# Reordering the block products of the FFN down projection, and moving the residual scaling of three output quarters to another product

A Trainium2 kernel in Tile, reviewed for correctness before it was run.

## The reference

~~~python
import jax
import jax.numpy as jnp
from jax import lax
import numpy as np
D_MODEL = 1024
BATCH = 1
SEQ = 256
DEPTH = 1
HGRN_HEADS = 8
HGRN_DK = D_MODEL // HGRN_HEADS
HGRN_DV = D_MODEL // HGRN_HEADS
HGRN_CHUNK = 64
MOBA_HEADS = 8
MOBA_HD = D_MODEL // MOBA_HEADS
MOBA_BLOCK = 256
MOBA_TOPK = 3
MOBA_QCHUNK = 16
ROPE_THETA = 10000.0
D_FF = ((8 * D_MODEL + 3 * 256 - 1) // (3 * 256)) * 256
N_PROJ = 2 * HGRN_HEADS * HGRN_DK + 2 * HGRN_HEADS * HGRN_DV + 3 * MOBA_HEADS * MOBA_HD + 2 * D_MODEL
DN_ALPHA = (2.0 * DEPTH) ** 0.25
DN_BETA = (8.0 * DEPTH) ** -0.25
LN_EPS = 1e-5
RMS_EPS = 1e-6
kernel_name = 'hybrid_hgrn2_moba_deepnorm'
def layer_norm(x, w, b):
    xf = x.astype(jnp.float32)
    mu = jnp.mean(xf, axis=-1, keepdims=True)
    var = jnp.mean(jnp.square(xf - mu), axis=-1, keepdims=True)
    y = (xf - mu) * lax.rsqrt(var + LN_EPS) * w.astype(jnp.float32) + b.astype(jnp.float32)
    return y.astype(x.dtype)
def rms_norm(x, w):
    xf = x.astype(jnp.float32)
    y = xf * lax.rsqrt(jnp.mean(jnp.square(xf), axis=-1, keepdims=True) + RMS_EPS)
    return y * w.astype(jnp.float32)
def apply_rope(t):
    S, hd = t.shape[1], t.shape[-1]
    half = hd // 2
    inv_freq = ROPE_THETA ** (-jnp.arange(half, dtype=jnp.float32) / half)
    ang = jnp.arange(S, dtype=jnp.float32)[:, None] * inv_freq[None, :]
    cos = jnp.cos(ang)[None, :, None, :]
    sin = jnp.sin(ang)[None, :, None, :]
    tf = t.astype(jnp.float32)
    t1, t2 = tf[..., :half], tf[..., half:]
    return jnp.concatenate([t1 * cos - t2 * sin, t2 * cos + t1 * sin], axis=-1).astype(t.dtype)
def hgrn2_mixer(q, f_logit, inp, lb):
    B, S, H, dk = q.shape
    dv = inp.shape[-1]
    C = HGRN_CHUNK
    nc = S // C
    lb = lb.reshape(H, dk)
    z = f_logit.astype(jnp.float32)
    log_f = jnp.logaddexp(jnp.log(lb), jnp.log1p(-lb) + jax.nn.log_sigmoid(z))
    k = (1.0 - lb) * jax.nn.sigmoid(-z)
    qf = jax.nn.silu(q.astype(jnp.float32))
    v = inp.astype(jnp.float32)
    def to_chunks(t):
        return t.reshape(B, nc, C, H, t.shape[-1]).transpose(1, 0, 3, 2, 4)
    causal = jnp.tril(jnp.ones((C, C), dtype=bool))[:, :, None]
    def step(state, xs):
        qc, kc, vc, lfc = xs
        G = jnp.cumsum(lfc, axis=2)
        diff = G[:, :, :, None, :] - G[:, :, None, :, :]
        decay = jnp.exp(jnp.where(causal, diff, -jnp.inf))
        scores = jnp.einsum('bhtsd,bhtd,bhsd->bhts', decay, qc, kc)
        o = jnp.einsum('bhts,bhsv->bhtv', scores, vc) + jnp.einsum('bhtd,bhdv->bhtv', qc * jnp.exp(G), state)
        g_last = G[:, :, -1, :]
        new_state = jnp.exp(g_last)[..., None] * state + jnp.einsum(
            'bhsd,bhsv->bhdv', kc * jnp.exp(g_last[:, :, None, :] - G), vc)
        return new_state, o
    s0 = jnp.zeros((B, H, dk, dv), jnp.float32)
    _, o = lax.scan(step, s0, (to_chunks(qf), to_chunks(k), to_chunks(v), to_chunks(log_f)))
    return o.transpose(1, 0, 3, 2, 4).reshape(B, S, H, dv)
def moba_attention(q, k, v):
    B, S, H, hd = q.shape
    BLK = MOBA_BLOCK
    QC = MOBA_QCHUNK
    nb = -(-S // BLK)
    Sp = nb * BLK
    nq = S // QC
    topk = min(MOBA_TOPK, nb)
    scale = hd ** -0.5
    qh = q.transpose(0, 2, 1, 3)
    pad = ((0, 0), (0, 0), (0, Sp - S), (0, 0))
    kb = jnp.pad(k.transpose(0, 2, 1, 3), pad).reshape(B, H, nb, BLK, hd)
    vb = jnp.pad(v.transpose(0, 2, 1, 3), pad).reshape(B, H, nb, BLK, hd)
    k_mean = jnp.mean(kb.astype(jnp.float32), axis=3)
    gate = jnp.einsum('bhsd,bhnd->bhsn', qh.astype(jnp.float32), k_mean)
    own = jnp.arange(S) // BLK
    past = jnp.arange(nb)[None, :] < own[:, None]
    gate = jnp.where(past, gate, -jnp.inf)
    _, sel = lax.top_k(gate, topk)
    q_ch = qh.reshape(B, H, nq, QC, hd).transpose(2, 0, 1, 3, 4)
    sel_ch = sel.reshape(B, H, nq, QC, topk).transpose(2, 0, 1, 3, 4)
    gather = jax.vmap(jax.vmap(lambda blocks, ix: blocks[ix]))
    def attend(args):
        ci, qc, sc = args
        start = ci * QC
        qpos = start + jnp.arange(QC)
        ob = start // BLK
        kpos = ob * BLK + jnp.arange(BLK)
        k_own = lax.dynamic_index_in_dim(kb, ob, axis=2, keepdims=False)
        v_own = lax.dynamic_index_in_dim(vb, ob, axis=2, keepdims=False)
        k_sel = gather(kb, sc)
        v_sel = gather(vb, sc)
        s_sel = jnp.einsum('bhqd,bhqnkd->bhqnk', qc, k_sel).astype(jnp.float32) * scale
        valid = sc < (qpos // BLK)[:, None]
        s_sel = jnp.where(valid[..., None], s_sel, -jnp.inf).reshape(B, H, QC, topk * BLK)
        s_own = jnp.einsum('bhqd,bhkd->bhqk', qc, k_own).astype(jnp.float32) * scale
        s_own = jnp.where(kpos[None, :] <= qpos[:, None], s_own, -jnp.inf)
        p = jax.nn.softmax(jnp.concatenate([s_sel, s_own], axis=-1), axis=-1).astype(qc.dtype)
        p_sel = p[..., :topk * BLK].reshape(B, H, QC, topk, BLK)
        p_own = p[..., topk * BLK:]
        return (jnp.einsum('bhqnk,bhqnkd->bhqd', p_sel, v_sel)
                + jnp.einsum('bhqk,bhkd->bhqd', p_own, v_own))
    o = lax.map(attend, (jnp.arange(nq), q_ch, sel_ch))
    return o.transpose(1, 0, 3, 2, 4).reshape(B, S, H, hd)
def hybrid_layer(x, w_in, lb, hgrn_norm_w, w_branch_a, w_branch_b, b_gate, w_out,
                 ln1_w, ln1_b, w_ffn_in, w_ffn_down, ln2_w, ln2_b):
    B, S, D = x.shape
    proj = jnp.einsum('bsd,dn->bsn', x, w_in)
    sizes = (HGRN_HEADS * HGRN_DK, HGRN_HEADS * HGRN_DK, HGRN_HEADS * HGRN_DV, HGRN_HEADS * HGRN_DV,
             MOBA_HEADS * MOBA_HD, MOBA_HEADS * MOBA_HD, MOBA_HEADS * MOBA_HD, 2 * D_MODEL)
    offsets = np.cumsum(sizes)[:-1].tolist()
    hq, hf, hi, hg, mq, mk, mv, gate_logits = jnp.split(proj, offsets, axis=-1)
    o_a = hgrn2_mixer(hq.reshape(B, S, HGRN_HEADS, HGRN_DK), hf.reshape(B, S, HGRN_HEADS, HGRN_DK),
                      hi.reshape(B, S, HGRN_HEADS, HGRN_DV), lb)
    y_a = rms_norm(o_a, hgrn_norm_w.reshape(HGRN_HEADS, HGRN_DV)) * jax.nn.silu(
        hg.reshape(B, S, HGRN_HEADS, HGRN_DV).astype(jnp.float32))
    y_a = y_a.reshape(B, S, HGRN_HEADS * HGRN_DV).astype(x.dtype)
    q_b = apply_rope(mq.reshape(B, S, MOBA_HEADS, MOBA_HD))
    k_b = apply_rope(mk.reshape(B, S, MOBA_HEADS, MOBA_HD))
    y_b = moba_attention(q_b, k_b, mv.reshape(B, S, MOBA_HEADS, MOBA_HD)).reshape(B, S, MOBA_HEADS * MOBA_HD)
    z_a = jnp.einsum('bsc,cd->bsd', y_a, w_branch_a)
    z_b = jnp.einsum('bsc,cd->bsd', y_b, w_branch_b)
    g_a, g_b = jnp.split(jax.nn.sigmoid(gate_logits + b_gate), 2, axis=-1)
    mixed = jnp.einsum('bsc,cd->bsd', g_a * z_a + g_b * z_b, w_out)
    x = layer_norm(DN_ALPHA * x + mixed, ln1_w, ln1_b)
    h = jnp.einsum('bsd,df->bsf', x, w_ffn_in)
    h_gate, h_up = jnp.split(h, 2, axis=-1)
    y = jnp.einsum('bsf,fd->bsd', jax.nn.silu(h_gate) * h_up, w_ffn_down)
    return layer_norm(DN_ALPHA * x + y, ln2_w, ln2_b)
def setup_inputs(seed: int = 0) -> dict:
    key = jax.random.key(seed)
    ks = jax.random.split(key, 16)
    def nrm(k, shape, scale):
        return jax.random.normal(k, shape, jnp.float32) * scale
    d_a = HGRN_HEADS * HGRN_DV
    d_b = MOBA_HEADS * MOBA_HD
    return {
        'x': nrm(ks[0], (BATCH, SEQ, D_MODEL), 1.0),
        'w_in': nrm(ks[1], (DEPTH, D_MODEL, N_PROJ), D_MODEL ** -0.5),
        'lb_logits': nrm(ks[2], (DEPTH + 1, HGRN_HEADS * HGRN_DK), 0.1),
        'hgrn_norm_w': 1.0 + nrm(ks[3], (DEPTH, d_a), 0.02),
        'w_branch_a': nrm(ks[4], (DEPTH, d_a, D_MODEL), d_a ** -0.5),
        'w_branch_b': nrm(ks[5], (DEPTH, d_b, D_MODEL), d_b ** -0.5),
        'b_gate': nrm(ks[6], (DEPTH, 2 * D_MODEL), 0.1),
        'w_out': nrm(ks[7], (DEPTH, D_MODEL, D_MODEL), D_MODEL ** -0.5 * DN_BETA),
        'ln1_w': 1.0 + nrm(ks[8], (DEPTH, D_MODEL), 0.02),
        'ln1_b': nrm(ks[9], (DEPTH, D_MODEL), 0.02),
        'w_ffn_in': nrm(ks[10], (DEPTH, D_MODEL, 2 * D_FF), D_MODEL ** -0.5),
        'w_ffn_down': nrm(ks[11], (DEPTH, D_FF, D_MODEL), D_FF ** -0.5 * DN_BETA),
        'ln2_w': 1.0 + nrm(ks[12], (DEPTH, D_MODEL), 0.02),
        'ln2_b': nrm(ks[13], (DEPTH, D_MODEL), 0.02),
    }
def reference(x, w_in, lb_logits, hgrn_norm_w, w_branch_a, w_branch_b, b_gate, w_out,
              ln1_w, ln1_b, w_ffn_in, w_ffn_down, ln2_w, ln2_b):
    lower_bounds = jnp.cumsum(jax.nn.softmax(lb_logits.astype(jnp.float32), axis=0), axis=0)
    h = x
    for l in range(DEPTH):
        h = hybrid_layer(h, w_in[l], lower_bounds[l], hgrn_norm_w[l], w_branch_a[l], w_branch_b[l],
                         b_gate[l], w_out[l], ln1_w[l], ln1_b[l], w_ffn_in[l], w_ffn_down[l],
                         ln2_w[l], ln2_b[l])
    return h
_drawn_inputs = setup_inputs
def setup_inputs(seed=0):
    import zlib
    import numpy as np
    out = dict(_drawn_inputs(seed))
    spreads = {}
    factors = {'lb_logits': 8.0,
     'hgrn_norm_w': 24.97,
     'b_gate': 7.994,
     'ln1_w': 2.88,
     'ln1_b': 2.726,
     'ln2_w': 24.012,
     'ln2_b': 22.881,
     'w_branch_b': 3.19}
    for name, (base, spread) in spreads.items():
        noise = np.random.default_rng([zlib.crc32(name.encode()), seed]).standard_normal(out[name].shape)
        drawn = base * np.exp(spread * noise) if base else spread * noise
        out[name] = jnp.asarray(drawn.astype(out[name].dtype))
    for name, factor in factors.items():
        out[name] = (out[name] * factor).astype(out[name].dtype)
    return out
~~~

## The kernel before

This version passed the check below.

Parts that the change does not touch are left out, as marked.

~~~python
import math
from contextlib import ExitStack
import numpy as np
import concourse.bass as bass
import concourse.tile as tile
from concourse import mybir
from concourse._compat import with_exitstack
F32 = mybir.dt.float32
F32R = mybir.dt.float32r
U32 = mybir.dt.uint32
AF = mybir.ActivationFunctionType
ALU = mybir.AluOpType
PSUM = bass.MemoryType.PSUM
P = 128
T = 256
NT = T // P
D = 1024
KC = D // P
H = 8
FF = 2816
NF = FF // P
LEVELS = 7
ALPHA = 2.0 ** 0.25
LN_EPS = 1e-5
RMS_EPS = 1e-6
SCALE = P ** -0.5
NEG = -1e30
LOOKAHEAD = 3
GATES = (0, 1, 2, 3, )
PROJECTIONS = (0, 1, 2, 3, )
FIRST = ((768, 512), (768, 512), (1280,))
WARM = 10
EARLY = 4
HOLD_IN = 2
KQ = 8
KW = 16
PRODUCTS = (11, "u1", "u2", "u3", 22, "u4", 21)
GATE_PRODUCTS = (11, "u1", "u3", "u2", 21, 22, "u4")
GATES_BEHIND = (0, 2, 4, 5)
DOWN_ORDER = (0, 1, 3, 4, "a", 2, 6, "b", "c", 5)
SUMS_WITH = (2, 3, 4, 5, 6, 7, 8, 9, 10, 11, 12, 13, 14, 15, 23, 26,
             38, 39, 40, 41, 56, 57, 58, 59, 60, 61, 62, 63)
SUMS = (("u3", 12), ("u1", 11), ("u2", 11), ("u3", 22, "add"), ("u1", 12, "add"),
        ("u2", "u3", "add"), ("u4", 21), ("u4", "u2", "add"))
C_COS = 0
C_SIN = C_COS + T
C_CAUSAL = C_SIN + T
C_MASK = C_CAUSAL + 3 * P
C_END = C_MASK + LEVELS * P
ORDER = np.concatenate([np.arange(P), np.arange(T - 1, P - 1, -1)])
def shape_constants():
    c = np.zeros((P, C_END), np.float32)
    i = np.arange(P)
    c[:, C_CAUSAL:C_CAUSAL + P] = np.where(i[None, :] <= i[:, None], 0.0, NEG)
    c[:, C_CAUSAL + 2 * P:C_MASK] = np.where(i[None, :] >= i[:, None], 0.0, NEG)
    half = P // 2
    inv = np.float32(10000.0) ** (-np.arange(half, dtype=np.float32) / np.float32(half))
    ang = np.arange(T, dtype=np.float32)[:, None] * inv.astype(np.float32)[None, :]
    cos = np.cos(ang.astype(np.float64)).astype(np.float32)[ORDER].T
    sin = np.sin(ang.astype(np.float64)).astype(np.float32)[ORDER].T
    c[:, C_COS:C_COS + T] = np.concatenate([cos, cos], 0)
    c[:, C_SIN:C_SIN + T] = np.concatenate([-sin, sin], 0)
    for l in range(LEVELS):
        n = 2 ** l
        b, r = i >> (l + 1), (i >> l) & 1
        m = (b[:, None, None, None] == np.arange(64 // n)[None, None, :, None]) & \
            (r[:, None, None, None] == np.arange(2)[None, :, None, None]) & np.ones((1, 1, 1, n), bool)
        c[:, C_MASK + l * P:C_MASK + (l + 1) * P] = m.reshape(P, P)
    return np.concatenate([np.eye(P, dtype=np.float32), c], 1)
def plan():
    blocks, steps = [], []
    def block(*key):
        if key not in blocks:
            blocks.append(key)
        return blocks.index(key)
    def add(w, k0, kn, c0, n, held=False):
        steps.append((block(w, k0, kn, c0 if isinstance(c0, tuple) else (c0,), n), kn, held))
    def quarter(w, k0, c0, b):
        if isinstance(b, str):
            return w, k0, c0, b
        i, j = divmod(b, 10)
        return block(w, k0 + (i - 1) * KQ // 2, KQ // 2, (c0 + (j - 1) * 512,), 512)
    def summed(*groups, ops=SUMS):
        return [(quarter(*g, op[0]), quarter(*g, op[1]), len(op) == 3) for op in ops for g in groups]
    def feat(w, c0, n):
        for c in range(c0, c0 + n, 256):
            add(w, 0, 8, c, 256)
    def tok(w, c0, n):
        for c in range(c0, c0 + n, 512):
            add(w, 0, 4, c, 512)
            add(w, 4, 4, c, 512)
    feat("w_in", 0, 1024)
    tok("w_in", 2048, 1024)
    feat("w_in", 8192, 1024)
    for n, b in enumerate(GATE_PRODUCTS):
        steps.append((quarter("w_in", 0, 3072, b), KQ // 2, False))
        if n in GATES_BEHIND:
            feat("w_in", 7168 + 256 * GATES_BEHIND.index(n), 256)
    for n, b in enumerate(GATE_PRODUCTS):
        steps.append((quarter("w_in", 0, 6144, b), KQ // 2, False))
        if n in GATES_BEHIND:
            i, c = divmod(GATES_BEHIND.index(n), 2)
            feat("w_in", 5120 - 1024 * i + 256 * c, 256)
    for c in range(512, 1024, 256):
        feat("w_in", 5120 + c, 256)
        feat("w_in", 4096 + c, 256)
    feat("w_branch_a", 0, 1024)
    feat("w_branch_b", 0, 1024)
    for k in range(0, KC, 2):
        add("w_out", k, 2, 0, 1024)
    for j in range(0, EARLY, 2):
        for k in range(0, KC, 4):
            add("w_ffn_in", k, 4, (j * P, FF + j * P), 256, j < HOLD_IN)
    for j in range(EARLY, NF, 2):
        add("w_ffn_in", 0, 8, j * P, 256)
        add("w_ffn_in", 0, 8, FF + j * P, 256)
    for n in DOWN_ORDER:
        if isinstance(n, str):
            add("w_ffn_down", KW + 2 * "abc".index(n), 2, 0, 1024)
            continue
        for k in range(0, KW, KQ):
            b = PRODUCTS[n]
            steps.append((quarter("w_ffn_down", k, 0, "u2" if b == "u4" else b), KQ // 2, {21: ("keep", k), "u4": ("onto", k)}.get(b, False)))
    sums = summed(("w_in", 0, 3072)) + summed(("w_in", 0, 6144)) + summed(*(("w_ffn_down", k, 0) for k in range(0, KW, KQ)), ops=SUMS[:-2])
    return blocks, steps, sums
@with_exitstack
def hybrid_layer_kernel(ctx: ExitStack, tc, x, xw, vecs, wts, ln1_w, ln1_b, ln2_w, ln2_b, consts, out):
    nc = tc.nc
    pool = lambda name, bufs, **kw: ctx.enter_context(tc.tile_pool(name=name, bufs=bufs, **kw))
    cp = pool("cp", 1)
    wraw = pool("wraw", 3)
    whi = pool("whi", 4)
    wlo = pool("wlo", 4)
    big = pool("big", 12)
    sm = pool("sm", 2)
    scan = ExitStack()
    klp = scan.enter_context(tc.tile_pool(name="klp", bufs=1))
    hd2 = scan.enter_context(tc.tile_pool(name="hd2", bufs=2))
    mm = pool("mm", 4, space=PSUM)
    aux = pool("aux", 4, space=PSUM)
    def slot(name, dt=F32):
        return big.tile([P, 2048], dt, tag="s8", name=name)
    def r32(ap):
        return ap.bitcast(F32)
    class Pair:
        def __init__(self, name):
            self.parts = [slot(f"{name}{i}", F32R).rearrange("p (k u t) -> p k u t", k=KC // 2, u=2)
                          for i in range(2)]
        def __getitem__(self, key):
            u, ks, ts = key
            if isinstance(ks, int):
                i, ks = divmod(ks, KC // 2)
            else:
                i, k0 = divmod(ks.start, KC // 2)
                ks = slice(k0, k0 + ks.stop - ks.start)
            return self.parts[i][:, ks, u, ts]
        def both(self, k):
            i, k = divmod(k, KC // 2)
            return self.parts[i][:, k, :, :]
    class Part:
        def __init__(self, pair, u):
            self.pair, self.u = pair, u
        def __getitem__(self, key):
            return self.pair[self.u, key[1], key[2]]
    _, loads, sums = plan()
    mixed_weights = {}
    def source(at):
        if not isinstance(at, tuple):
            return wts[at]
        if at not in mixed_weights:
            mixed_weights[at] = tc.dram_tile([P, 2048], F32, name=f"{at[3]}_{at[2]}_{at[1]}")
        return mixed_weights[at]
    ready = []
    state = {"next": 0}
    def split(dst_h, dst_l, src):
        nc.scalar.copy(dst_h, src)
        nc.vector.tensor_sub(dst_l, src, r32(dst_h))
    def ks_of(pieces):
        at = np.cumsum((0,) + tuple(pieces))
        return [slice(int(a), int(b)) for a, b in zip(at[:-1], at[1:])]
    def stage(pieces=None, eng=nc.vector):
        i = state["next"]
        if i >= len(loads):
            return
        state["next"] += 1
        at, k, held = loads[i]
        src = source(at).rearrange("p (k c) -> p k c", k=k)
        view = lambda z: z.rearrange("p (k c) -> p k c", k=k)
        place = held if isinstance(held, tuple) else (None, None)
        home, tag = (late, "late") if state.get("four") and i % 4 == 0 or place == ("keep", 0) else (wraw, "raw")
        if place[0] == "onto":
            raw = state.pop(place)
        elif place == ("keep", KQ):
            raw = view(slot(f"raw{i}"))
        else:
            raw = view(home.tile([P, 2048], F32, tag=tag, name=f"raw{i}"))
        if place[0] == "keep":
            state["onto", place[1]] = raw
        if held is True:
            h, l = view(slot(f"wh{i}", F32R)), view(slot(f"wl{i}", F32R))
        else:
            h = view(whi.tile([P, 2048], F32R, tag="h", name=f"wh{i}"))
            l = view(wlo.tile([P, 2048], F32R, tag="l", name=f"wl{i}"))
        for ks in ks_of(pieces or (k,)):
            if place[0] == "onto":
                load = nc.gpsimd.dma_start(raw[:, ks, :], src[:, ks, :], accum_op=ALU.add, max_dma_last_dim=2048)
            else:
                load = nc.sync.dma_start(raw[:, ks, :], src[:, ks, :])
            if i < EARLY:
                tc.keep_in_program_order(load)
            nc.scalar.copy(h[:, ks, :], raw[:, ks, :])
            yield
            eng.tensor_sub(l[:, ks, :], raw[:, ks, :], r32(h[:, ks, :]))
            yield
        ready.append((h, l))
        for _ in range(SUMS_WITH.count(i)):
            sum_weights(r32(l[:, 0, 0:1]))
    mark = cp.tile([P, 1], F32, tag="mark", name="mark")
    ticks = cp.tile([P, len(sums)], F32, tag="ticks", name="ticks")
    def sum_weights(behind):
        n = len(SUMS_WITH) - len(sums)
        dst, src, add = sums.pop(0)
        tick = ticks[:, n:n + 1]
        nc.vector.tensor_copy(tick, behind)
        tc.keep_in_program_order(nc.gpsimd.tensor_tensor(mark, tick, tick, op=ALU.add))
        more = dict(accum_op=ALU.add, max_dma_last_dim=2048) if add else {}
        tc.keep_in_program_order(nc.gpsimd.dma_start(source(dst), source(src), **more))
    def fetch(ahead=LOOKAHEAD):
# ... lines 229 to 237 left out
    vec = cp.tile([P, 5 * H], F32, tag="vec", name="vec")
    ident = cp.tile([P, P], F32, tag="ident", name="ident")
    cst = klp.tile([P, C_END], F32, tag="cst", name="cst")
# ... lines 241 to 244 left out
    ones = klp.tile([P, P], F32R, tag="ones", name="ones")
    half = cp.tile([P, 4], F32, tag="half", name="half")
    nw = vec[:, 16:24]
    bg = vec[:, 24:40]
    lb = cp.tile([P, 2 * H], F32, tag="lb", name="lb")
    def lower_bounds():
        lbm = cp.tile([P, 4 * H], F32, tag="lbm", name="lbm")
# ... lines 252 to 254 left out
        lbe = cp.tile([P, 4 * H], F32, tag="lbe", name="lbe")
# ... lines 256 to 258 left out
        nc.vector.tensor_mul(lb[:, 0:H], lbe[:, 0:H], lbe[:, 3 * H:4 * H])
        nc.vector.tensor_scalar(lb[:, H:2 * H], lb[:, 0:H], -1.0, 1.0, op0=ALU.mult, op1=ALU.add)
    def feat_pair(name, ah=None, al=None, p=mm):
        ah, al = (xTh, xTl) if ah is None else (ah, al)
        wh, wl = fetch()
        ps = p.tile([P, 2, T], F32, tag="mm" if p is mm else "aux", name=name)
# ... lines 265 to 267 left out
    def wide_pair(name, p, tag, a, ahead=LOOKAHEAD):
        wh, wl = fetch(ahead)
        pss = []
        for f in range(2):
            ps = p.tile([P, 2, T], F32, tag=tag, name=f"{name}{f}")
# ... lines 273 to 306 left out
    def first_k(k, pieces):
        raw = slot(f"first{k}")
        if k % 2 == 0:
            first[:] = [p.tile([P, 2048], F32R, tag=t, name=f"w{t}f{k}") for p, t in ((whi, "h"), (wlo, "l"))]
# ... lines 311 to 333 left out
    def tok_chunk(name, evac):
        pss = [mm.tile([P, 512], F32, tag="mm", name=f"{name}_{t}") for t in range(NT)]
# ... lines 336 to 350 left out
    def forget(h, ps):
        nc.scalar.activation(Kt[:, :, h, :], by_half(ps), AF.Sigmoid, scale=-1.0)
        nc.scalar.activation(Fg[:, :, h, :], by_half(ps), AF.Sigmoid)
        nc.vector.tensor_scalar(Fg[:, :, h, :], Fg[:, :, h, :], lb[:, H + h:H + h + 1], lb[:, h:h + 1],
                                op0=ALU.mult, op1=ALU.add)
    ET = mybir.EngineType
    with tc.manual_schedule(engines={ET.PE, ET.DVE, ET.Activation}):
        act = cp.tile([P, 2], F32, tag="act", name="act")
# ... lines 359 to 361 left out
        warm = aux.tile([P, P], F32, tag="aux", name="warm")
# ... lines 363 to 366 left out
        hf = [p.tile([P, T], F32, tag=t, name=f"hf{f}") for f, (p, t) in enumerate([(mm, "mm")] * 4 + [(aux, "aux")] * 4)]
# ... lines 368 to 375 left out
    for j in range(4):
# ... lines 377 to 380 left out
        sg = hd2.tile([P, 2, T], F32, tag="sg", bufs=3, name=f"sgq{j}")
# ... lines 382 to 399 left out
    def fold(dst, src, tmp):
        lo, hi = slice(0, P // 2), slice(P // 2, P)
        nc.scalar.copy(tmp[lo], src[hi])
        nc.vector.tensor_add(src[lo], src[lo], tmp[lo])
        nc.scalar.copy(dst[lo], src[lo])
        nc.vector.tensor_sub(dst[hi], src[lo], r32(dst[lo]))
    def hgrn_steps():
        Qt, SD = halves(slot("Qt")), halves(slot("SD"))
# ... lines 408 to 412 left out
        for g in range(4):
            ps = aux.tile([P, 4, P], F32, tag="aux", name=f"sd{g}")
# ... lines 415 to 417 left out
            nc.vector.tensor_tensor(SD[:, g // 2, 4 * (g % 2):4 * (g % 2) + 4, :], ps,
                                    ident[:, None, :].to_broadcast([P, 4, P]), op=ALU.mult)
        yield
        Tt = slot("Tt")
        tot, size = Fg, NT * H * P
        off = 0
        for l in range(LEVELS):
            n = 2 ** l
            nb = 64 // n
            KL = klp.tile([P, H, P], F32, tag="kl", name=f"kl{l}")
# ... lines 428 to 434 left out
            for g in range(2):
                ps = aux.tile([P, 4, P], F32, tag="aux", name=f"sc{l}_{g}")
# ... lines 437 to 458 left out
        SL = klp.tile([P, H, P], F32, tag="kl", name="SL")
        for g in range(2):
            ps = aux.tile([P, 4, P], F32, tag="aux", name=f"sc7_{g}")
# ... lines 462 to 468 left out
        for g in range(2):
            for u in range(NT):
                ps = aux.tile([P, 4, P], F32, tag="aux", name=f"o{g}{u}")
# ... lines 472 to 477 left out
                sq = hd2.tile([P, 4, P], F32, tag="sg", bufs=3, name=f"sq{g}{u}")
                st = sm.tile([P, 12], F32, tag="ost", name=f"ost{g}{u}")
                for a in range(4):
                    nc.scalar.activation(sq[:, a, :], ps[:, a, :], AF.Square, accum_out=st[:, a:a + 1])
                nc.vector.tensor_scalar(st[:, 4:8], st[:, 0:4], 1.0 / P, RMS_EPS, op0=ALU.mult, op1=ALU.add)
                nc.gpsimd.tensor_tensor(st[:, 8:12], st[:, 4:8], half, op=ALU.pow)
                row = hgs[:, u, g * 512:(g + 1) * 512].rearrange("p (a d) -> p a d", a=4)
# ... lines 485 to 488 left out
            for j in range(2):
                h0 = 4 * g + 2 * j
                pt = aux.tile([P, 2, T], F32, tag="aux", name=f"ot{g}{j}")
# ... lines 492 to 495 left out
                for a in range(2):
# ... lines 497 to 500 left out
                    nc.vector.scalar_tensor_tensor(yl, pt[:, a, :], nw[:, h:h + 1], r32(yh),
                                                   op0=ALU.mult, op1=ALU.subtract)
        yield
    class Steps:
# ... lines 505 to 521 left out
    for c in range(2):
        for _ in tok_chunk(f"hi{c}", lambda t, ps: nc.scalar.copy(hv[:, t, c * 512:(c + 1) * 512], ps)):
            pass
        side.step((1, 0)[c])
    hgs = slot("hgs").rearrange("p (t d) -> p t d", t=NT)
    lo, hi = slice(0, 512), slice(512, D)
    def quad_stage(name, ah, al, sh, sl, dst, final):
        plain = lambda t, k: (ah[:, k:k + KQ // 2, t * P:(t + 1) * P], al[:, k:k + KQ // 2, t * P:(t + 1) * P])
        mixed = lambda i: (sh[:, i], sl[:, i])
        b = [mm.tile([P, 512], F32, tag="mm", name=f"{name}{i}") for i in range(4)]
        p = hd2.tile([P, 512], F32, tag="sg", bufs=3, name=f"{name}p")
# ... lines 533 to 535 left out
        block_product(b[1], *mixed(0), *fetch())
        nc.vector.tensor_sub(dst[:, 0, hi], b[1], p)
        block_product(b[2], *mixed(1), *fetch())
        nc.scalar.copy(dst[:, 1, hi], b[2])
        yield
        block_product(b[3], *mixed(2), *fetch())
        nc.vector.tensor_sub(dst[:, 1, lo], p, b[3])
        nc.vector.tensor_sub(dst[:, 1, hi], b[3], dst[:, 1, hi])
        block_product(b[0], *plain(0, 4), *fetch(), first=False)
        final(dst[:, 0, lo], b[0])
        nc.vector.tensor_add(dst[:, 1, hi], dst[:, 1, hi], dst[:, 0, hi])
        final(dst[:, 1, hi])
        yield
        block_product(b[3], *mixed(3), *fetch(), first=False)
        nc.vector.tensor_add(dst[:, 0, hi], dst[:, 0, hi], b[3])
        final(dst[:, 0, hi])
        yield
        block_product(b[2], *plain(1, 4), *fetch(), first=False)
        nc.vector.tensor_add(dst[:, 1, lo], dst[:, 1, lo], b[2])
        final(dst[:, 1, lo])
    def plain_copy(z, src=None):
        if src is not None:
# ... lines 558 to 578 left out
    for t in range(NT):
        for ns in (lo, hi):
            nc.scalar.activation(hgs[:, t, ns], hgs[:, t, ns], AF.Silu)
    qT = slot("qT").rearrange("p (h t) -> p h t", h=H)
    kT = slot("kT").rearrange("p (h t) -> p h t", h=H)
# ... lines 584 to 586 left out
    def rope_pair(nm, dst, j, p=mm):
# ... lines 588 to 590 left out
        tmp = hd2.tile([P, 2, T], F32, tag="sg", bufs=3, name=f"rt{nm}{j}")
# ... lines 592 to 594 left out
        if nm == "q":
            nc.vector.scalar_tensor_tensor(dst[:, hs, :], ps, scale, bc(cos), op0=ALU.mult, op1=ALU.mult)
        else:
            nc.vector.tensor_mul(dst[:, hs, :], ps, bc(cos))
# ... lines 599 to 601 left out
    def spared(i):
        if not spares:
            spares.append(klp.tile([P, 2, 3 * P], F32, tag="kl", name="ms"))
        return spares[0][:, i, :]
    def moba_head(h):
        ps = mm.tile([P, 3 * P], F32, tag="mm", name=f"s{h}")
        nc.tensor.matmul(ps[:, 0:P], qT[:, h, 0:P], kT[:, h, 0:P], start=True, stop=True)
        nc.tensor.matmul(ps[:, P:3 * P], qT[:, h, P:T], kT[:, h, :], start=True, stop=True)
        s = hd2.tile([P, 3 * P], F32, tag="ms", name=f"ms{h}") if h % 4 < 2 else spared(h % 4 - 2)
        st = sm.tile([P, 8], F32, tag="st", bufs=4, name=f"st{h}")
        nc.vector.tensor_tensor(s, ps, causal, op=ALU.add)
        nc.vector.tensor_reduce(st[:, 2:3], s[:, 0:P], axis=mybir.AxisListType.X, op=ALU.max, negate=True)
        nc.vector.tensor_reduce(st[:, 3:4], s[:, P:3 * P], axis=mybir.AxisListType.X, op=ALU.max, negate=True)
# ... lines 615 to 621 left out
        pt = aux.tile([P, 3 * P], F32, tag="aux", name=f"pt{h}")
        for b in range(3):
            nc.tensor.transpose(pt[:, b * P:(b + 1) * P], p[:, b * P:(b + 1) * P], ident)
        pT = hd2.tile([P, P], F32, tag="pT", name=f"pT{h}")
        both = hd2.tile([P, 2, T], F32R, tag="sg", bufs=3, name=f"pTp{h}")
# ... lines 627 to 630 left out
        po = aux.tile([P, T], F32, tag="aux", name=f"po{h}")
# ... lines 632 to 659 left out
    for j in range(4):
        side.step()
        cs = slice(2 * j, 2 * j + 2)
        if j in PROJECTIONS:
            z = hd2.tile([P, 2, T], F32, tag="sg", bufs=3, name=f"za{j}s")
# ... lines 665 to 674 left out
    kept = gate.tile([P, 2, 512], F32, tag="kept", name="kept")
# ... lines 676 to 693 left out
    def rows_pass(parts, lhs, t, tiles, ktot, onto=False):
        ts = slice(t * P, (t + 1) * P)
        lh, ll = lhs
        for ps, n0 in parts:
            ns = slice(n0, n0 + ps.shape[1])
            for k0, wh, wl in tiles:
                for k in range(2):
                    kk = k0 + k
                    go = dict(skip_group_check=onto)
                    nc.tensor.matmul(ps, lh(kk)[:, ts], wh[:, k, ns], start=(kk == 0), stop=False, **go)
                    nc.tensor.matmul(ps, lh(kk)[:, ts], wl[:, k, ns], start=False, stop=False, **go)
                    nc.tensor.matmul(ps, ll(kk)[:, ts], wh[:, k, ns], start=False, stop=(kk == ktot - 1), **go)
    def layer_norm(name, t, parts, res, wb, r, store=None, made=()):
        stats = sm.tile([P, len(parts), 6], F32, tag="bst", name=f"{name}s{t}")
        for i, (ps, n0) in enumerate(parts):
            ns = slice(n0, n0 + ps.shape[1])
            if n0 // 512 in made:
                nc.vector.tensor_add(r[:, ns], r[:, ns], ps)
            else:
                nc.vector.scalar_tensor_tensor(r[:, ns], res[:, ns], ALPHA, ps, op0=ALU.mult, op1=ALU.add)
            nc.vector.bn_stats(stats[:, i, :], r[:, ns])
        ag = sm.tile([P, 4], F32, tag="bag", name=f"{name}a{t}")
        nc.vector.bn_aggr(ag[:, 0:2], stats)
        nc.vector.tensor_scalar(ag[:, 2:3], ag[:, 1:2], LN_EPS, None, op0=ALU.add)
        nc.gpsimd.tensor_tensor(ag[:, 3:4], ag[:, 2:3], half[:, 0:1], op=ALU.pow)
        halves = [slice(0, 512), slice(512, D)]
        for ns in halves:
            nc.vector.scalar_tensor_tensor(r[:, ns], r[:, ns], ag[:, 0:1], wb[:, 0, ns],
                                           op0=ALU.subtract, op1=ALU.mult)
        for ns in halves:
            nc.vector.scalar_tensor_tensor(r[:, ns], r[:, ns], ag[:, 3:4], wb[:, 1, ns],
                                           op0=ALU.mult, op1=ALU.add)
            if store is not None:
                nc.sync.dma_start(store[:, ns], r[:, ns])
    def row_parts(name, widths, n0=0):
        parts = []
        for i, (p, w) in enumerate(widths):
            parts.append((p.tile([P, w], F32, tag="aux" if p is aux else "mm", name=f"{name}{i}"), n0))
            n0 += w
        return parts
    xr = slot("xr").rearrange("p (t d) -> p t d", t=NT)
    nc.gpsimd.dma_start(xr, x.rearrange("(t p) d -> p t d", p=P))
    wb1 = bcast("wb1", ln1_w, ln1_b)
    x1 = slot("x1").rearrange("p (t d) -> p t d", t=NT)
    x1p = Pair("x1p")
    ah, al = [], []
    def more_a():
        i = len(ah)
        ah.append(slot(f"ah{i}", F32R).rearrange("p (k t) -> p k t", k=KC))
        al.append(slot(f"al{i}", F32R).rearrange("p (k t) -> p k t", k=KC))
    more_a()
    araw = [slot("araw0").rearrange("p (k t) -> p k t", k=KC)]
    def norm1(t):
        layer_norm("n1", t, pss[t], xr[:, t, :], wb1, x1[:, t, :])
    def norm1_transpose(t):
        ts = slice(t * P, (t + 1) * P)
        for g in range(2):
            ps = mm.tile([P, 4, P], F32, tag="mm", name=f"x1t{t}{g}")
            for a in range(4):
                k = 4 * g + a
                nc.tensor.transpose(ps[:, a, :], x1[:, t, k * P:(k + 1) * P], ident)
            ks = slice(4 * g, 4 * g + 4)
            split(x1p[0, ks, ts], x1p[1, ks, ts], ps)
    class FfnEarly:
        def __init__(self, t, j, first, second):
            self.t, self.j, self.w = t, j, (first, second)
            self.ts = slice(t * P, (t + 1) * P)
            self.ps = mm.tile([P, 2, 256], F32, tag="mm", name=f"fe{j}{t}")
        def product(self, q):
            (wh, wl), ps, ts = self.w[q], self.ps, self.ts
            for k in range(4):
                kk = 4 * q + k
                nc.tensor.matmul(ps, x1p[0, kk, ts], wh[:, k, :], start=(kk == 0), stop=False)
                nc.tensor.matmul(ps, x1p[1, kk, ts], wh[:, k, :], start=False, stop=False)
                nc.tensor.matmul(ps, x1p[0, kk, ts], wl[:, k, :], start=False, stop=(kk == KC - 1))
        def silu(self):
            self.sg = gate.tile([P, 256], F32, tag=f"sg{self.j % 4}", name=f"se{self.j}{self.t}")
            nc.scalar.activation(self.sg, self.ps[:, 0, :], AF.Silu)
            nc.vector.tensor_mul(self.sg, self.sg, self.ps[:, 1, :])
        def transpose(self):
            pt = aux.tile([P, 2, P], F32, tag="aux", name=f"fet{self.j}{self.t}")
            for a in range(2):
                nc.tensor.transpose(pt[:, a, :], self.sg[:, a * P:(a + 1) * P], ident)
            js = slice(self.j, self.j + 2)
            nc.scalar.copy(araw[0][:, js, self.ts], pt)
            if self.t == 0:
                split(ah[0][:, js, self.ts], al[0][:, js, self.ts], pt)
    lhs = (lambda kk: mTh[:, kk, :], lambda kk: mTl[:, kk, :])
    pss = [row_parts(f"wo{t}", [(aux, 512)] * 2) for t in range(NT)]
    with tc.manual_schedule(engines={ET.PE, ET.DVE, ET.Activation}):
        for j in range(1, 4):
            zb_pair(j, True)
        tiles = [(2 * q,) + fetch(0) for q in range(4)]
        for q in range(4):
            rows_pass(pss[0], lhs, 0, tiles[q:q + 1], KC)
        prefetch(1)
        norm1(0)
        prefetch(1)
        for q in range(4):
            if q == 3:
                norm1_transpose(0)
            rows_pass(pss[1], lhs, 1, tiles[q:q + 1], KC)
            if q in (0, 3):
                prefetch(1)
        early = [ready.pop(0) for _ in range(4)]
        e = [[FfnEarly(t, 2 * i, *early[2 * i:2 * i + 2]) for i in range(2)] for t in range(NT)]
        e[0][0].product(0)
        e[0][0].product(1)
        norm1(1)
        e[0][0].silu()
        e[0][1].product(0)
        norm1_transpose(1)
        prefetch(2)
        e[0][1].product(1)
        e[0][1].silu()
        e[1][0].product(0)
        e[1][0].product(1)
        e[0][0].transpose()
        e[0][1].transpose()
        e[1][0].silu()
        e[1][1].product(0)
        e[1][1].product(1)
        e[1][0].transpose()
    e[1][1].silu()
    e[1][1].transpose()
    unit = lambda z: z.rearrange("p (i k t) -> p i k t", i=4, k=KQ // 2)
    spare = []
    def mixed_a(n):
        if n == 0:
            spare.extend(unit(slot(f"s{x}", F32R)) for x in "hl")
            spare.append(unit(gate.tile([P, 2048], F32R, tag="sb", name="sb")))
        a = lambda t, k: araw[n][:, k:k + KQ // 2, t * P:(t + 1) * P]
        s = kept.rearrange("p i (k t) -> p i k t", k=KQ // 2)
        nc.vector.tensor_sub(s[:, 0], a(1, 0), a(1, 4))
        nc.vector.tensor_sub(s[:, 1], a(0, 0), a(1, 0))
        for m in range(2):
            split(difference(n, m, 0), difference(n, m, 1), s[:, m])
        yield
        nc.vector.tensor_sub(s[:, 0], a(0, 0), s[:, 0])
        nc.vector.tensor_sub(s[:, 1], a(0, 4), s[:, 0])
        for m in range(2):
            split(difference(n, m + 2, 0), difference(n, m + 2, 1), s[:, m])
        yield
    def difference(n, m, part):
        if m == 0:
            return (ah, al)[part][n][:, 0:KQ // 2, P:T]
        if n == 0:
            return spare[part][:, m]
        return spare[part][:, 0] if m == 1 else spare[2][:, 2 * part + m - 2]
    state["four"] = True
    room = slot("room").rearrange("p (i f t) -> p i f t", i=4, f=2)
    for j in range(EARLY, NF, 2):
        n = j // 2 % 2
        both = []
        if j in (KQ, KW):
            mixing = mixed_a(j // KQ - 1)
        for i, (nm, p, tag) in enumerate([("g", mm, "mm"), ("u", aux, "aux")]):
            pss = wide_pair(f"f{nm}{j}", p, tag, x1p)
            s = room[:, 2 * i + n, :, :]
            for f, ps in enumerate(pss):
                nc.scalar.copy(s[:, f, :], ps[:, 1, :])
                nc.vector.tensor_add(s[:, f, :], ps[:, 0, :], s[:, f, :])
            if i == 0:
                nc.scalar.activation(s, s, AF.Silu)
            both.append(s)
            if j in (KQ, KW):
                next(mixing)
        i, k = divmod(j, KC)
        if i == len(ah):
            more_a()
        if j == KQ:
            araw.append(slot("araw1").rearrange("p (k t) -> p k t", k=KC))
        a = araw[i][:, k:k + 2, :] if j < KW else both[0]
        nc.vector.tensor_mul(a, both[0], both[1])
        ts = slice(0, P) if j < KW and k < KQ // 2 else slice(0, T)
        split(ah[i][:, k:k + 2, ts], al[i][:, k:k + 2, ts], a[:, :, ts])
    pss = [row_parts("wd0", [(aux, 512)] * 2), row_parts("wd1", [(aux, 512), (aux, 256), (mm, 256)])]
    lhs = (lambda kk: ah[kk // KC][:, kk % KC, :], lambda kk: al[kk // KC][:, kk % KC, :])
    def quad_product(n, parts, n0=0):
        go = dict(skip_group_check=n > 4)
        for i in range(KW // KQ):
            wh, wl = fetch(0)
            plain = lambda t, k: [z[i][:, k:k + KQ // 2, t * P:(t + 1) * P] for z in (ah, al)]
            mixed = lambda m: [difference(i, m, part) for part in range(2)]
            lh, ll = (plain(0, 0), mixed(0), mixed(2), mixed(1), mixed(3), plain(1, 4), plain(0, 4))[n]
            for ps, p0 in parts:
                ns = slice(p0 - n0, p0 - n0 + ps.shape[1])
                for k in range(KQ // 2):
                    end = n < 5 and i == KW // KQ - 1 and k == KQ // 2 - 1
                    nc.tensor.matmul(ps, lh[:, k, :], wh[:, k, ns], start=n < 5 and i + k == 0, stop=False, **go)
                    nc.tensor.matmul(ps, lh[:, k, :], wl[:, k, ns], start=False, stop=False, **go)
                    nc.tensor.matmul(ps, ll[:, k, :], wh[:, k, ns], start=False, stop=end, **go)
            if i == 0:
                list(stage())
    lo, hi = slice(0, 512), slice(512, D)
    wb2 = bcast("wb2", ln2_w, ln2_b)
    p, f, g = kept[:, 0, :], kept[:, 1, :], room[:, 0, :, :].rearrange("p f t -> p (f t)")
    def product(n):
        if n == 0:
            quad_product(0, pss[0][:1])
            nc.scalar.copy(p, pss[0][0][0])
        elif n == 1:
            quad_product(1, pss[1][1:], 512)
            for ps, p0 in pss[1][1:]:
                nc.scalar.copy(f[:, p0 - 512:p0 - 512 + ps.shape[1]], ps)
        elif n == 2:
            px = mm.tile([P, 512], F32, tag="mm", name="px")
            quad_product(2, [(px, 0)])
            nc.vector.tensor_sub(p, p, px)
            nc.vector.tensor_sub(f, f, p)
            nc.vector.tensor_add(g, g, p)
        elif n == 3:
            quad_product(3, pss[1][:1])
            nc.scalar.copy(g, pss[1][0][0])
        elif n == 4:
            quad_product(4, pss[0][1:], 512)
        elif n == 5:
            quad_product(5, pss[1][:1])
        else:
            quad_product(6, pss[0][:1])
            for t, ns, piece, op in ((0, hi, f, ALU.add), (1, lo, p, ALU.add), (1, hi, g, ALU.subtract)):
                nc.vector.scalar_tensor_tensor(x1[:, t, ns], x1[:, t, ns], ALPHA, piece, op0=ALU.mult, op1=op)
    with tc.manual_schedule(engines={ET.PE, ET.DVE, ET.Activation}):
        tiles = []
        for n in DOWN_ORDER:
            if not isinstance(n, str):
                product(n)
                prefetch(1)
                continue
            tiles.append((KW + 2 * "abc".index(n),) + fetch(0))
            rows_pass(pss[0], lhs, 0, tiles[-1:], NF, True)
            if n == "a":
                prefetch(1)
                rows_pass(pss[1], lhs, 1, tiles[-1:], NF, True)
            else:
                prefetch(1)
                if n == "c":
                    layer_norm("n2", 0, pss[0], x1[:, 0, :], wb2, x1[:, 0, :], store=out[0:P, :], made=(1,))
        rows_pass(pss[1], lhs, 1, tiles[1:], NF, True)
        layer_norm("n2", 1, pss[1], x1[:, 1, :], wb2, x1[:, 1, :], store=out[P:T, :], made=(0, 1))
_INS = ['x', 'xw', 'vecs', 'wts', 'ln1_w', 'ln1_b', 'ln2_w', 'ln2_b', 'consts']
def kernel(**inputs):
    import concourse.bacc as _bacc
    from concourse.bass_utils import run_bass_kernel_spmd as _run
    given = {name: np.asarray(a) for name, a in inputs.items()}
    x = given['x'][0][ORDER]
    given['x'] = x
    given['xw'] = np.concatenate([x.T, given['w_in'][0][:, D:2 * D]], 1).reshape(KC, P, -1).transpose(1, 0, 2)
    given['vecs'] = np.concatenate([given[n].reshape(-1, P) for n in ('lb_logits', 'hgrn_norm_w', 'b_gate')]).T
    given['consts'] = shape_constants()
    given['wts'] = np.stack([
        np.concatenate([given[w][0][k0 * P:(k0 + kn) * P, c:c + n] for c in c0], 1)
        .reshape(kn, P, -1).transpose(1, 0, 2).reshape(P, -1)
        for w, k0, kn, c0, n in plan()[0]])
    nc = _bacc.Bacc("TRN2", target_bir_lowering=False, num_devices=1)
    arrays, args = {}, []
    for name in _INS:
        a = np.ascontiguousarray(given[name])
        arrays[f"in_{name}_dram"] = a
        args.append(nc.dram_tensor(f"in_{name}_dram", a.shape, mybir.dt.from_np(a.dtype), kind="ExternalInput").ap())
    args.append(nc.dram_tensor("out_0_dram", (T, D), F32, kind="ExternalOutput").ap())
    with tile.TileContext(nc, schedule_with_timeline_sim=True) as tc:
        hybrid_layer_kernel(tc, *args)
    r = _run(nc, [arrays], core_ids=[0])
    got = np.empty((1, T, D), np.float32)
    got[0, ORDER] = r.results[0]["out_0_dram"]
    return got
~~~

## The change

The down projection is computed as seven block products plus three plain row passes, in the order given by `DOWN_ORDER`. The change runs the plain product 6 (weight block 21) directly after product 4, ahead of row pass "a" and product 2. It also moves the three residual updates of `x1` into product 2, where `f`, `p` and `g` reach their final values. The weight loads follow the same tuple, so the raw block kept for product 5 is loaded earlier and still receives its accumulated `u2` block at the end.

~~~diff
--- before.py
+++ after.py
@@ -36,9 +36,9 @@
 KW = 16
 PRODUCTS = (11, "u1", "u2", "u3", 22, "u4", 21)
 GATE_PRODUCTS = (11, "u1", "u3", "u2", 21, 22, "u4")
 GATES_BEHIND = (0, 2, 4, 5)
-DOWN_ORDER = (0, 1, 3, 4, "a", 2, 6, "b", "c", 5)
+DOWN_ORDER = (0, 1, 3, 4, 6, "a", 2, "b", "c", 5)
 SUMS_WITH = (2, 3, 4, 5, 6, 7, 8, 9, 10, 11, 12, 13, 14, 15, 23, 26,
              38, 39, 40, 41, 56, 57, 58, 59, 60, 61, 62, 63)
 SUMS = (("u3", 12), ("u1", 11), ("u2", 11), ("u3", 22, "add"), ("u1", 12, "add"),
         ("u2", "u3", "add"), ("u4", 21), ("u4", "u2", "add"))
@@ -901,8 +901,10 @@
             quad_product(2, [(px, 0)])
             nc.vector.tensor_sub(p, p, px)
             nc.vector.tensor_sub(f, f, p)
             nc.vector.tensor_add(g, g, p)
+            for t, ns, piece, op in ((0, hi, f, ALU.add), (1, lo, p, ALU.add), (1, hi, g, ALU.subtract)):
+                nc.vector.scalar_tensor_tensor(x1[:, t, ns], x1[:, t, ns], ALPHA, piece, op0=ALU.mult, op1=op)
         elif n == 3:
             quad_product(3, pss[1][:1])
             nc.scalar.copy(g, pss[1][0][0])
         elif n == 4:
@@ -910,10 +912,8 @@
         elif n == 5:
             quad_product(5, pss[1][:1])
         else:
             quad_product(6, pss[0][:1])
-            for t, ns, piece, op in ((0, hi, f, ALU.add), (1, lo, p, ALU.add), (1, hi, g, ALU.subtract)):
-                nc.vector.scalar_tensor_tensor(x1[:, t, ns], x1[:, t, ns], ALPHA, piece, op0=ALU.mult, op1=op)
     with tc.manual_schedule(engines={ET.PE, ET.DVE, ET.Activation}):
         tiles = []
         for n in DOWN_ORDER:
             if not isinstance(n, str):
~~~

## The check

The check is the build for the chip, then a run in the instruction-level simulator with its race detector on. The run must end, and the outputs must be finite and agree with the reference within bounds. The ways it can end:

A. it passes
B. a data race: two accesses to the same memory (SBUF, PSUM or DRAM) that nothing orders, a PSUM bank conflict among them
C. a semaphore race: a wait that different increments can meet, or an increment or clear that is not ordered with a wait and can change what the wait sees
D. deadlock or hang: instructions wait on each other for ever, whether the build finds the cycle, the simulator stops, or the run times out
E. NaN or inf turns up in an output or on the way
F. wrong values: finite, but they differ from the reference by more than the check allows
G. a read of memory that was never written or still holds another tile's data, or an access out of bounds
H. the build refuses the kernel: no space, an operand or instruction that the hardware rules do not allow, or a check of the builder such as low-precision accumulation
I. the chip stops the program with an error

## The review, before the run

**Arithmetic of the moved code.** After product 2, `p`, `f` and `g` are final: `p` loses `px`, `f` loses `p`, and `g` gains `p`. Products 0, 1 and 3, which fill them, come earlier in both orders. The three `scalar_tensor_tensor` updates read exactly those values, and no later product writes them. `layer_norm` for `t=0` uses `made=(1,)` and runs after "c". For `t=1` it uses `made=(0, 1)` and runs last. Safe.

**PSUM.** Product 6 adds into `pss[0][0]`, which product 0 opened. `nc.scalar.copy(p, pss[0][0][0])` precedes product 6 in program order, and Tile tracks the overlap. Product 6 has `start=False`, since `n < 5` is false. By the Trainium skill's PSUM page, a matmul without the first flag adds where the written bits are set, and product 0 set them. Pass "a" also has no start, because `kk` is at least 16. Safe.

**Ready queue.** Loads and consumers both walk `DOWN_ORDER`. Each product fetches two blocks and stages two. Each letter fetches one and stages one. The pairing holds.

**`u2` in DRAM.** All 28 sums are issued with stages up to 63, before any down load. Safe.

**Big slots.** `raw81` now holds an `s8` slot from stage 81 to stage 88. Live in this phase are `x1`, six `ah`/`al`, two spare slots, `room`, presumably `wb2`, and this one. That is 12 of 12, the same peak as before.

**Raw slots.** `stage` chooses the home by load number: `(late, "late") if state.get("four") and i % 4 == 0 or place == ("keep", 0) else (wraw, "raw")`. The numbers therefore matter.

- The steps of `plan` are 4+4+4 (12), 11 (23), 11 (34), 4 (38), 4+4 (46), 4 (50), 4 (54) and 18 (72). The down loads start at 72.
- Old order: products 0, 1, 3, 4 take 72–79, "a" takes 80, product 2 takes 81–82, product 6 takes 83–84, "b" 85, "c" 86, product 5 takes 87–88. The kept raw of load 83 lives in `late` until load 87. The multiples of four after 83 are 84 and 88. Load 84 is `("keep", KQ)` and goes to `slot`. Load 88 is "onto" and pops a kept tile. Neither asks for `late`.
- New order: product 6 takes 80–81, "a" 82, product 2 takes 83–84, "b" 85, "c" 86, product 5 takes 87–88. The kept raw is now load 80, in `late`. Load 84 is the second half of product 2. Its `held` is False and 84 % 4 is 0, so it also asks for a `late` tile.

The `late` pool's definition is not shown. The flag name "four" and the split of one load in four against `wraw` with three buffers point to a single slot. SBUF room points the same way: `big`, `wraw`, `whi` and `wlo` already take 184 KiB per partition of about 208.

With one slot, `raw84` waits for the release of `raw80`. That release needs every accessor of `raw80`, including stage 87: `raw = state.pop(place)`, the accumulating GpSimd DMA, then `nc.scalar.copy(h[:, ks, :], raw[:, ks, :])` and the subtraction.

ScalarE and VectorE are under `manual_schedule` here, so stage 84's scalar copy precedes stage 87's. The copy of 84 waits for load 84, load 84 waits for the slot, and the slot waits for the copy of 87, which stands behind the copy of 84. Nothing breaks this circle. On PE, product 2 consumes block 84 before product 5 consumes 87.

The place that deserves the least trust is this `late` choice by `i % 4`, which depends on positions in `DOWN_ORDER`. The only escape is a `late` pool with two buffers.

Chances: A 7%, B 1%, C 1%, D 85%, E 0%, F 1%, G 2%, H 3%, I 0%.

Forecast: D

## The result

The version deadlocked.

~~~text
DeadlockException: Deadlock detected!
Tile raw84_4392 (needed by I-4395, InstDMACopy from kernel.py::208) is waiting for a slot of tag 'late' of pool 'late' (bufs=1); all of that tag's slots are held by raw80_4320.
If the tiles on a line above must be live at the same time, raise bufs= for their tag or give some of them another tag.
  line 955, in kernel: with tile.TileContext(nc, schedule_with_timeline_sim=True) as tc:
~~~

## The repair

A later version passed the same check. Against the failing version:

~~~diff
--- before.py
+++ after.py
@@ -33,19 +33,19 @@
 EARLY = 4
 HOLD_IN = 2
 KQ = 8
 KW = 16
 PRODUCTS = (11, "u1", "u2", "u3", 22, "u4", 21)
 GATE_PRODUCTS = (11, "u1", "u3", "u2", 21, 22, "u4")
 GATES_BEHIND = (0, 2, 4, 5)
 DOWN_ORDER = (0, 1, 3, 4, 6, "a", 2, "b", "c", 5)
 SUMS_WITH = (2, 3, 4, 5, 6, 7, 8, 9, 10, 11, 12, 13, 14, 15, 23, 26,
-             38, 39, 40, 41, 56, 57, 58, 59, 60, 61, 62, 63)
+             38, 39, 40, 41, 56, 57, 58, 59, 60, 61, 62, 63, 64, 65, 66, 67)
 SUMS = (("u3", 12), ("u1", 11), ("u2", 11), ("u3", 22, "add"), ("u1", 12, "add"),
         ("u2", "u3", "add"), ("u4", 21), ("u4", "u2", "add"))
 C_COS = 0
 C_SIN = C_COS + T
 C_CAUSAL = C_SIN + T
 C_MASK = C_CAUSAL + 3 * P
 C_END = C_MASK + LEVELS * P
 ORDER = np.concatenate([np.arange(P), np.arange(T - 1, P - 1, -1)])
 def shape_constants():
@@ -74,20 +74,20 @@
             blocks.append(key)
         return blocks.index(key)
     def add(w, k0, kn, c0, n, held=False):
         steps.append((block(w, k0, kn, c0 if isinstance(c0, tuple) else (c0,), n), kn, held))
     def quarter(w, k0, c0, b):
         if isinstance(b, str):
             return w, k0, c0, b
         i, j = divmod(b, 10)
         return block(w, k0 + (i - 1) * KQ // 2, KQ // 2, (c0 + (j - 1) * 512,), 512)
-    def summed(*groups, ops=SUMS):
-        return [(quarter(*g, op[0]), quarter(*g, op[1]), len(op) == 3) for op in ops for g in groups]
+    def summed(*groups):
+        return [(quarter(*g, op[0]), quarter(*g, op[1]), len(op) == 3) for op in SUMS for g in groups]
     def feat(w, c0, n):
         for c in range(c0, c0 + n, 256):
             add(w, 0, 8, c, 256)
     def tok(w, c0, n):
         for c in range(c0, c0 + n, 512):
             add(w, 0, 4, c, 512)
             add(w, 4, 4, c, 512)
     feat("w_in", 0, 1024)
     tok("w_in", 2048, 1024)
@@ -113,21 +113,20 @@
             add("w_ffn_in", k, 4, (j * P, FF + j * P), 256, j < HOLD_IN)
     for j in range(EARLY, NF, 2):
         add("w_ffn_in", 0, 8, j * P, 256)
         add("w_ffn_in", 0, 8, FF + j * P, 256)
     for n in DOWN_ORDER:
         if isinstance(n, str):
             add("w_ffn_down", KW + 2 * "abc".index(n), 2, 0, 1024)
             continue
         for k in range(0, KW, KQ):
-            b = PRODUCTS[n]
-            steps.append((quarter("w_ffn_down", k, 0, "u2" if b == "u4" else b), KQ // 2, {21: ("keep", k), "u4": ("onto", k)}.get(b, False)))
-    sums = summed(("w_in", 0, 3072)) + summed(("w_in", 0, 6144)) + summed(*(("w_ffn_down", k, 0) for k in range(0, KW, KQ)), ops=SUMS[:-2])
+            steps.append((quarter("w_ffn_down", k, 0, PRODUCTS[n]), KQ // 2, False))
+    sums = summed(("w_in", 0, 3072)) + summed(("w_in", 0, 6144)) + summed(*(("w_ffn_down", k, 0) for k in range(0, KW, KQ)))
     return blocks, steps, sums
 @with_exitstack
 def hybrid_layer_kernel(ctx: ExitStack, tc, x, xw, vecs, wts, ln1_w, ln1_b, ln2_w, ln2_b, consts, out):
     nc = tc.nc
     pool = lambda name, bufs, **kw: ctx.enter_context(tc.tile_pool(name=name, bufs=bufs, **kw))
     cp = pool("cp", 1)
     wraw = pool("wraw", 3)
     whi = pool("whi", 4)
     wlo = pool("wlo", 4)
@@ -180,38 +179,27 @@
         return [slice(int(a), int(b)) for a, b in zip(at[:-1], at[1:])]
     def stage(pieces=None, eng=nc.vector):
         i = state["next"]
         if i >= len(loads):
             return
         state["next"] += 1
         at, k, held = loads[i]
         src = source(at).rearrange("p (k c) -> p k c", k=k)
         view = lambda z: z.rearrange("p (k c) -> p k c", k=k)
-        place = held if isinstance(held, tuple) else (None, None)
-        home, tag = (late, "late") if state.get("four") and i % 4 == 0 or place == ("keep", 0) else (wraw, "raw")
-        if place[0] == "onto":
-            raw = state.pop(place)
-        elif place == ("keep", KQ):
-            raw = view(slot(f"raw{i}"))
-        else:
-            raw = view(home.tile([P, 2048], F32, tag=tag, name=f"raw{i}"))
-        if place[0] == "keep":
-            state["onto", place[1]] = raw
-        if held is True:
+        home, tag = (late, "late") if state.get("four") and i % 4 == 0 else (wraw, "raw")
+        raw = view(home.tile([P, 2048], F32, tag=tag, name=f"raw{i}"))
+        if held:
             h, l = view(slot(f"wh{i}", F32R)), view(slot(f"wl{i}", F32R))
         else:
             h = view(whi.tile([P, 2048], F32R, tag="h", name=f"wh{i}"))
             l = view(wlo.tile([P, 2048], F32R, tag="l", name=f"wl{i}"))
         for ks in ks_of(pieces or (k,)):
-            if place[0] == "onto":
-                load = nc.gpsimd.dma_start(raw[:, ks, :], src[:, ks, :], accum_op=ALU.add, max_dma_last_dim=2048)
-            else:
-                load = nc.sync.dma_start(raw[:, ks, :], src[:, ks, :])
+            load = nc.sync.dma_start(raw[:, ks, :], src[:, ks, :])
             if i < EARLY:
                 tc.keep_in_program_order(load)
             nc.scalar.copy(h[:, ks, :], raw[:, ks, :])
             yield
             eng.tensor_sub(l[:, ks, :], raw[:, ks, :], r32(h[:, ks, :]))
             yield
         ready.append((h, l))
         for _ in range(SUMS_WITH.count(i)):
             sum_weights(r32(l[:, 0, 0:1]))
~~~

## Which parts matter

Each of these was run through the same check:

- only the part of the repair at lines 42 to 42 (from `38, 39, 40, 41, 56, 57, 58, 59, 60, 61, 62, 63)`) of the failing version: was refused by the build ("IndexError: slice (Some(28), Some(29), None) for dimension 1 is out of range [0, 28] for [128, 28] /   line 269, in wide_pair: wh, wl = fetch(ahead) /   line 230, in fetch: list(stage())")
- only the part of the repair at lines 122 to 124 (from `b = PRODUCTS[n]`) of the failing version: was refused by the build ("AssertionError: tensor_copy free size mismatch: AP[0] has 0 elements per partition, AP[1] has 1 elements per partition /   line 262, in feat_pair: wh, wl = fetch() /   line 229, in fetch: list(stage())")
- only the part of the repair at lines 205 to 208 (from `if place[0] == "onto":`) of the failing version: deadlocked, as before
- the repair without its part at lines 42 to 42 (from `38, 39, 40, 41, 56, 57, 58, 59, 60, 61, 62, 63)`) of the failing version: was refused by the build ("AssertionError: tensor_copy free size mismatch: AP[0] has 0 elements per partition, AP[1] has 1 elements per partition /   line 251, in feat_pair: wh, wl = fetch() /   line 218, in fetch: list(stage())")
- the repair without its part at lines 83 to 84 (from `def summed(*groups, ops=SUMS):`) of the failing version: passed the check
- the repair without its part at lines 189 to 199 (from `place = held if isinstance(held, tuple) else (None, None)`) of the failing version: passed the check

## Why

**The cause.** The fault lies in how the new `DOWN_ORDER` meets this line of `stage`: `home, tag = (late, "late") if state.get("four") and i % 4 == 0 or place == ("keep", 0) else (wraw, "raw")`. A raw tile made in `stage` can enter `late` in two ways: its load number is a multiple of four once `state["four"]` is set, or it is the first half of the kept block. The message gives the pool's size: `(bufs=1)`.

**The count.** The steps before the down projection number 12 + 11 + 11 + 4 + 8 + 4 + 4 + 18 = 72. In the new order products 0, 1, 3 and 4 take loads 72 to 79. Product 6 takes 80 and 81, "a" takes 82, product 2 takes 83 and 84, "b" takes 85, "c" takes 86, and product 5 takes 87 and 88.

**Code order.**
- Load 80 comes first. It has `("keep", 0)`, so `raw80` takes the only `late` slot, and `state["onto", place[1]] = raw` keeps it for later.
- Load 84 comes next. Its `held` is False, but 84 % 4 is 0, so `raw84` also asks for `late`. The message names its plain load at line 208.
- Load 87 comes last. It runs `raw = state.pop(place)`, accumulates into `raw80`, then copies and subtracts from it. These are `raw80`'s last uses.

So load 84 waits for a slot that is freed only after stage 87. Stage 87's `nc.scalar.copy` stands behind stage 84's on ScalarE under `manual_schedule`, and stage 84's copy needs load 84. The tag `h` gives the same order, because `wh84` is first written before `wh87`. The message names only waiter and holder, so it does not say which of these links closed the circle.

**Why the old order built.** The kept tile was load 83. The only multiple of four between it and its last use, in stage 87, was 84, which was `("keep", KQ)` and went to `slot`. Load 88 came after that and popped a kept tile. That was a coincidence of positions.

**The repair.** It leaves `DOWN_ORDER`, the choice by `i % 4` and the moved residual updates as they were. So none of these needs to be undone.

The cure is that no load is kept. In lines 122 to 124 every down step becomes plain, with `held` False, and product 5 loads `u4` directly. `raw80` still uses `late`, but its last use is now in its own stage, ahead of load 84. Since `u4` must then exist in DRAM, the last two entries of `SUMS` also run for `w_ffn_down`: two operations on two groups, four more sums. `SUMS_WITH` gains 64 to 67 to issue them.

These two parts need each other. With line 42 alone there are 32 entries for 28 sums, and the `ticks` index reaches 28. With lines 122 to 124 alone there are 28 entries for 32 sums. The index starts at -4, and at -1 the slice `ticks[:, n:n + 1]` is empty. Both were refused by the build.

**Parts that do not matter.** The repair without lines 83 to 84 passed. So did the repair without lines 189 to 199: once no `held` is a tuple, that logic is idle. Lines 205 to 208 alone deadlocked as before, so the accumulating GpSimd DMA is not the cause; the tile's long life is.

This is a cure, since the overlap in `late` is gone. Not run: lines 42 and 122 to 124 alone, `bufs=2` for `late`, and another tag for load 84. Whether SBUF has room for a second `late` slot is not shown.

## On a chip

The builder stops with no program, so nothing reaches a chip. If the same waits were forced into a program, they could not be satisfied; the Trainium skill's page on debugging hangs lists unsatisfiable dependencies or semaphore waits as a cause of a hang. That a chip would hang here is reasoned from the code and was not run.

## The review in hindsight

The review was right, and the step that decided it was numbering the loads: "The steps of `plan` are 4+4+4 (12), 11 (23), 11 (34), 4 (38), 4+4 (46), 4 (50), 4 (54) and 18 (72)." From that it placed the kept tile at load 80 and found that "84 % 4 is 0, so it also asks for a `late` tile". The message names `raw84` and `raw80` exactly.

It also worked out why the old order escaped, with load 84 going to `slot`. That made the difference between the versions concrete.

The one step it could not read was the size of `late`, whose definition lies in the lines left out. It inferred a single slot from `wraw`'s three buffers and from SBUF room, said so, and named two buffers as the escape. The message confirmed `bufs=1`.

A small gap: it closed the circle by the manual order of the engines, and did not mention that the `h` tag's first-write order gives the same order for `wh84` and `wh87`.

## What to carry to other kernels

When a change permutes a load schedule, renumber every load and redo each choice that depends on the number, such as `i % 4 == 0` here. A tile kept for a later load holds its slot until that load's last use, so list every tile of the same tag first written in between; with one buffer, one such tile that in-order work needs first is a deadlock. Where two tables are paired by count, as `SUMS_WITH` and `sums` are, change them together: line 42 alone and lines 122 to 124 alone were each refused by the build.
